# A change to a kernel

A Trainium2 kernel in raw Bass. Each change is traced through the code before it is run; then its result is given, and at the end why.

## The inputs

From the reference program:

~~~python
D_MODEL = 1024
BATCH = 1
SEQ = 512
DEPTH = 2
CTX_LEN = 256
GRID_W = 64
N_MIXERS = 4
GROUP_W = D_MODEL // N_MIXERS
D_MIX = GROUP_W * N_MIXERS
HEAD_DIM = 64
HG_DK = 64
HG_DV = 64
HG_HEADS = GROUP_W // HG_DV
HG_CHUNK = 64
GA_HEADS = GROUP_W // HEAD_DIM
GA_KV = GA_HEADS // 2
DF_V = 64
DF_QK = DF_V // 2
DF_HEADS = GROUP_W // DF_V
WN_HEADS = GROUP_W // HEAD_DIM
WN_KV = WN_HEADS // 2
WINDOW = 128
Q_BLOCK = 128
ROPE_THETA = 10000.0
LN_EPS = 1e-5
RMS_EPS = 1e-6
IN_WIDTHS = (
    HG_HEADS * HG_DK, HG_HEADS * HG_DV, HG_HEADS * HG_DK, HG_HEADS * HG_DK,
    GA_HEADS * HEAD_DIM, GA_KV * HEAD_DIM, GA_KV * HEAD_DIM,
    DF_HEADS * 2 * DF_QK, DF_HEADS * 2 * DF_QK, DF_HEADS * DF_V,
    WN_HEADS * HEAD_DIM, WN_KV * HEAD_DIM, WN_KV * HEAD_DIM,
    D_MIX,
)
IN_WIDTH = sum(IN_WIDTHS)
SPLIT_AT = tuple(int(v) for v in np.cumsum(IN_WIDTHS)[:-1])
DEPTH_2 = 1
MIX_W = D_MODEL // N_MIXERS
N_Q_HEADS = MIX_W // HEAD_DIM
N_KV_HEADS = 2
GMLP_GROUPS = 4
def setup_inputs(seed=0):
    out = dict(first_inputs(seed))
    for name, value in second_inputs(seed + 1).items():
        if name != "x":
            out[name + "_2"] = value
    return out
def setup_inputs(seed=0):
    import zlib
    import numpy as np
    out = dict(_drawn_inputs(seed))
    spreads = {}
    factors = {'ctx': 2.81,
     'b_ada': 4.551,
     'hg_lb_logits': 8.0,
     'hg_norm_g': 23.847,
     'ga_q_norm_g': 27.336,
     'ga_k_norm_g': 26.377,
     'df_lambda': 5.825,
     'df_subln_g': 35.593,
     'wn_sink': 64.0}
    for name, (base, spread) in spreads.items():
        noise = np.random.default_rng([zlib.crc32(name.encode()), seed]).standard_normal(out[name].shape)
        drawn = base * np.exp(spread * noise) if base else spread * noise
        out[name] = __import__('jax').numpy.asarray(drawn.astype(out[name].dtype))
    for name, factor in factors.items():
        out[name] = (out[name] * factor).astype(out[name].dtype)
    return out
~~~

## The kernel

This version passes the check below. Parts that the changes do not touch are left out, as marked.

~~~python
import math
from contextlib import ExitStack
import numpy as np
import concourse.bass as bass
from concourse import mybir
from concourse.alu_op_type import AluOpType as ALU
F32 = mybir.dt.float32
U8 = mybir.dt.uint8
I32 = mybir.dt.int32
F32R = mybir.dt.float32r
ACT = mybir.ActivationFunctionType
AX = mybir.AxisListType.X
P = 128
D = 1024
KT = D // P
SEQ, CTX = 512, 256
TOK = SEQ + CTX
LT, CT = SEQ // P, CTX // P
TT = LT + CT
DEPTH = 2
GRID_W = 64
HD = 64
DQ = 32
NH, NKV = 4, 2
IN_W = 3840
C_AQ, C_AI, C_FF, C_FB, C_B, C_C, C_CV, C_D, C_G = 0, 256, 512, 768, 1024, 1536, 2048, 2304, 2816
N_CMP, CMP_LEN, CMP_STRIDE, CMP_HID = 31, 32, 16, 128
# ... lines 28 to 31 left out
RMS_EPS, LN_EPS = 1e-6, 1e-5
ALPHA = (2.0 * DEPTH) ** 0.25
SLOT = 1024
N_SLOTS = 6
ARENA = 50632
LOG_FLOOR = 1e-19
N_LEVELS = 9
FIRST_STATE = 7
FM2 = (768, 896, 1548, 1804, 1676, 1932, 2316, 2572, 2444, 2700, 2060, 2188)
N1, N2, BS, CB, CW, SW, BG = 0, 8, 16, 20, 22, 84, 90
BRANCHES = ("cmp", "sel", "win")
# ... lines 43 to 47 left out
class Steps:
    def __init__(self, sem):
        self.sem, self.count, self.value, self.counted = sem, 0, {}, False
# ... lines 51 to 57 left out
    def at(self, *name):
        assert name in self.value or not self.counted, name
        return self.sem, self.value.get(name, 1)
    def now(self):
        return self.sem, self.count
class Loads:
    def __init__(self, sem):
        self.sem, self.count, self.value, self.counted = sem, 0, {}, False
# ... lines 66 to 72 left out
    def at(self, *name):
        assert name in self.value or not self.counted, name
        return self.sem, self.value.get(name, 1)
    def now(self):
        return self.sem, self.count
class Weights:
    def __init__(self, slots, sems):
        self.slots, self.sems = slots, sems
        self.source, self.dims, self.place, self.split = [], [], {}, []
    def add(self, key, source, dims, split=False):
        self.place[key] = len(self.source)
        self.source.append(source)
        self.dims.append(dims)
        self.split.append(split)
# ... lines 87 to 89 left out
    def view(self, *key):
        return self.view_of(self.place[key])
    def landed(self, *key):
        n = self.place[key]
        return self.sems[n % N_SLOTS], 16 * (n // N_SLOTS + 1)
    def number(self, *key):
        return self.place[key]
def alongside(main, n_main, filler, n_filler):
    done = 0
    for i, _ in enumerate(main):
        while done * n_main < (i + 1) * n_filler:
            if next(filler, None) is None:
                break
            done += 1
    for _ in filler:
        pass
def run(stream):
    for _ in stream:
# ... lines 108 to 113 left out
    return ap.rearrange("p (n s h) -> p n s h", s=2, h=h)
# ... lines 115 to 124 stand in the diff
    def wide(key, w, k):
        ring.add(key, w[k * P:(k + 1) * P, :].rearrange("p (k n) -> p k n", k=1), (1, D), True)
    for n in range(4):
        rows(("ada", 0, n), a["w_ada"][0], 512 * n, 512)
    for l in range(DEPTH):
        w = a["w_in"][l]
        for t in range(2):
# ... lines 132 to 142 stand in the diff
        if l < DEPTH - 1:
            for l_, n in later_ada(l):
                rows(("ada", l_, n), a["w_ada"][l_], 512 * n, 512)
# ... lines 146 to 166 left out
def build(nc, a, out):
    ctx = ExitStack()
    with ctx:
        def sem(name):
            return ctx.enter_context(nc.semaphore(name))
        base = ctx.enter_context(nc.sbuf_tensor("arena", [P, ARENA], F32))
        arena_at = nc.sbuf_base - 4 * ARENA
        def part(start, n):
            return nc.alloc_sbuf_tensor_at(f"part_{start}_{n}", [P, n], F32R, offset=arena_at + 4 * start)[:]
        def parts(start, count, n):
            return [part(start + i * n, n) for i in range(count)]
        class Region:
            def __init__(self, start, size):
                self.start, self.size, self.at = start, size, 0
            def reset(self):
                self.at = 0
            def cut(self, *dims):
                n = int(np.prod(dims))
                assert self.at + n <= self.size, (self.at, n, self.size)
                ap = base[:, self.start + self.at:self.start + self.at + n]
                self.at += n
                if len(dims) == 2:
                    return ap.rearrange("p (a b) -> p a b", a=dims[0])
                if len(dims) == 3:
                    return ap.rearrange("p (a b c) -> p a b c", a=dims[0], b=dims[1])
                return ap
            def cut_at(self, at, *dims):
                self.at = at
                return self.cut(*dims)
        at = 0
        regions = []
        for size in (6144, 17152, 4608, 6144, 7680, N_SLOTS * SLOT, 2760):
            regions.append(Region(at, size))
            at += size
        assert at == ARENA, at
        R_HT, R_WORK, R_V, R_G, R_QK, R_RING, R_TMP = regions
        def tile(name, shape, dt=F32):
            return ctx.enter_context(nc.sbuf_tensor(name, [P] + shape, dt))
        ident = tile("ident", [P])
        level_mask = tile("level_mask", [7, P], U8)
        cos64, sin64 = tile("cos64", [LT, HD]), tile("sin64", [LT, HD])
# ... lines 208 to 212 left out
        ada_t = tile("ada_t", [DEPTH, 24, 2])
# ... lines 214 to 223 left out
        def bank(b):
            return psum[:, b, :]
        slots = [R_RING.cut(SLOT) for _ in range(N_SLOTS)]
        ring = Weights(slots, [sem(f"weights_{i}") for i in range(N_SLOTS)])
        list_weights(ring, a)
        stage = R_TMP.cut(P)
# ... lines 230 to 238 stand in the diff
        gain_b = R_TMP.cut(384)
        t_small = R_TMP.cut(3, 24)
        stage_x = [base[:, R_WORK.start + i * D:R_WORK.start + (i + 1) * D] for i in range(TT)]
# ... lines 242 to 251 stand in the diff
        queries_t, heads_t = R_V.cut_at(0, 2, 256), R_V.cut(2, 256)
        o_bcd = R_WORK.cut_at(R_WORK.size - TT * D, TT * 768).rearrange("p (m n) -> p m n", m=TT)
# ... lines 254 to 310 left out
        def steps(name):
            every_steps.append(Steps(sem(name)))
            return every_steps[-1]
        def loads(name):
            every_steps.append(Loads(sem(name)))
# ... lines 316 to 319 left out
        stage_ended = steps("stage_ended")
        mm_done, turn_done = steps("products_by_pe"), steps("transposes_by_pe")
        scan_mm, att_mm = steps("scan_products_by_pe"), steps("attention_products_by_pe")
# ... lines 323 to 328 stand in the diff
        lam_act, lam_dve = steps("lambda_by_act"), steps("lambda_by_dve")
        pad_pool = steps("pads_cleared_by_pool")
        qt_act, ot_act = steps("queries_turned_by_act"), steps("heads_read_by_act")
# ... lines 332 to 345 left out
        hi_act, lo_dve = steps("high_parts_by_act"), steps("low_parts_by_dve")
        xhi_act, xlo_dve = steps("data_high_by_act"), steps("data_low_by_dve")
# ... lines 348 to 351 left out
        def last_q_of(l):
            return TT if l < DEPTH - 1 else LT
        def hg_tiles(l):
            spans = [(0, SEQ), (SEQ, TOK)]
            out_ = [("q", s, t0, t1) for s, (t0, t1) in enumerate(spans[0:2 if l < DEPTH - 1 else 1])]
            return out_ + [(name, s, t0, t1) for name in ("f", "b") for s, (t0, t1) in enumerate(spans)]
# ... lines 358 to 369 left out
        def state_terms(l, j):
            terms = [(e_s[FIRST_STATE % 2][:, 0, j * P:(j + 1) * P], states[:, STATE_AT["pair"] + (j ^ 1), :])]
            if j < LT:
                terms.append((e_s[(FIRST_STATE + 1) % 2][:, 0, j * P:(j + 1) * P], states[:, STATE_AT["half"] + (1 - j // 2), :]))
                for d in range(2):
                    terms.append((e_q[:, d, j * P:(j + 1) * P], states[:, STATE_AT["context"] + d, :]))
# ... lines 376 to 381 stand in the diff
        def raw_turn(l, tag, m):
            return {"b": 0, "c": TT, "d": 2 * TT}[tag] + m
        def raw_user(l, n):
            tag = "bcd"[n // TT]
# ... lines 386 to 392 stand in the diff
                return rows_dve.at("k", tag, l, m)
# ... lines 394 to 506 left out
        def tensor_program(pe):
# ... lines 508 to 546 left out
            def product_tile(tag, l, m, b, lhs, kt, last, c0, c1, first):
                for k in range(kt):
                    if first and k % 2 == 0:
                        pe.wait_ge(*ring.landed(tag, l, k // 2))
                    mm = pe.matmul(bank(b)[:, c0:c1], lhs[:, k, m * P:(m + 1) * P], ring.view(tag, l, k // 2)[:, k % 2, c0:c1],
                                   start=k == 0, stop=k == kt - 1)
                    if last and k % 2:
# ... lines 554 to 559 stand in the diff
                        pe.wait_ge(*ring.landed(tag, l, k // 2))
                    mm = pe.matmul(bank(b), lhs[:, k, m * P:(m + 1) * P], ring.view(tag, l, k // 2)[:, k % 2, :], start=k == 0, stop=k == KT - 1)
                    if last and k % 2:
                        mm.then_inc(mm_done(("weights", ring.number(tag, l, k // 2))), 1)
                    if k == KT - 1 and not last:
                        mm.then_inc(mm_done(("tile", tag, l, m)), 1)
                    if k % 2:
                        yield True
# ... lines 568 to 578 stand in the diff
            def scan(l, t):
                banks = scan_banks(l)
                def level_mm(level, keys, queries, evacuated):
                    for g in range(0, scan_groups(l), 2):
# ... lines 583 to 585 left out
                        for j in range(lo_tile, hi_tile):
                            for hh in range(2):
                                rows, cols = slice(64 * hh, 64 * hh + 64), slice(j * P, (j + 1) * P)
# ... lines 589 to 650 left out
            def turn_keys(l, tag, m):
                n_q, n_k, d, _ = HEADS[tag]
# ... lines 653 to 658 left out
            def stream(l, t):
                tiles = stream_tiles(t)
                for p, (tag, m) in enumerate(tiles):
# ... lines 662 to 668 stand in the diff
                    yield True
                for tag, m in tiles[-2:]:
                    turn_keys(l, tag, m)
            def gate_and_ada(l):
# ... lines 673 to 678 stand in the diff
                    yield from ada(later_ada(l))
# ... lines 680 to 691 left out
            def scores(l, k):
# ... lines 693 to 698 left out
                lo, hi = columns(kind, m)
# ... lines 700 to 782 left out
            def layer_end(l):
                last_q = last_q_of(l)
# ... lines 785 to 807 left out
                if l < DEPTH - 1:
                    pe.wait_ge(*tail_dve.at("z", l, last_q - 1))
                    modulate(l + 1, last_q - 1, z[:, last_q - 1, :])
            def layer(l):
                for t in range(2):
# ... lines 813 to 819 stand in the diff
                layer_end(l)
# ... lines 821 to 829 left out
            def feature_mm(i, b):
                open_bank(b)
                pe.wait_ge(*ring.landed("fm", i))
# ... lines 833 to 927 left out
            def product_3(dst, hi, lo, x_hi_, x_lo_, first, last):
                pe.matmul(dst, lo, x_hi_, start=first, stop=False)
                pe.matmul(dst, hi, x_lo_, start=False, stop=False)
                return pe.matmul(dst, hi, x_hi_, start=False, stop=last)
# ... lines 932 to 1013 left out
        def scalar_program(act):
            def copy(dst, src):
                return act.activation(dst, src, ACT.Copy)
# ... lines 1017 to 1019 left out
            def ada(parts_):
                for p, (l, n) in enumerate(parts_):
                    if (l, n) == (0, 4):
                        act.wait_ge(*rows_pool.at("q", "d", 0, TT - 1))
                    act.wait_ge(*mm_done.at("weights", ring.number("ada", l, n, KT // 2 - 1)))
                    if p >= 2:
                        act.wait_ge(*turn_done.at("ada", *parts_[p - 2]))
                    copy(raw[n % 2], bank(0)).then_inc(ada_act(("row", l, n)), 1)
                    yield True
# ... lines 1029 to 1043 stand in the diff
                act.wait_ge(*scan_dve.at("inputs", l, t))
                act.activation(f_s[:], f_s[:], ACT.Ln).then_inc(scan_act(("ln", l, t)), 1)
            def scan(l, t):
# ... lines 1047 to 1066 left out
                def read_states(use, n, first):
                    act.wait_ge(*scan_mm.at("state", l, t, *use))
                    for hh in range(2):
                        rows, cols = slice(64 * hh, 64 * hh + 64), slice(64 * hh, 64 * hh + 64)
                        x = copy(states[rows, first:first + n, cols], bank(banks[("state",) + use])[rows, 0:n * P].rearrange("p (j n) -> p j n", n=P)[:, :, cols])
                    x.then_inc(scan_act(("state", l, t) + use), 1)
                for g in range(scan_groups(l)):
                    lo_tile, hi_tile = group_tiles(g)
                    act.wait_ge(*scan_mm.at("level", l, t, -1, g))
                    copy(att[:, g % 2, lo_tile:hi_tile, :],
                         bank(banks["level", -1, g])[:, 0:(hi_tile - lo_tile) * P].rearrange("p (j n) -> p j n", n=P)).then_inc(scan_act(("base", l, t, g)), 1)
# ... lines 1078 to 1080 left out
                for level in range(FIRST_STATE + 1):
# ... lines 1082 to 1087 stand in the diff
                    yield True
                act.wait_ge(*scan_dve.at("update", l, t, N_LEVELS - 1))
                act.activation(e_q, f_s[:, :, 0:SEQ], ACT.Exp)
                act.activation(e_k, r_s[:, :, SEQ:TOK], ACT.Exp).then_inc(scan_act(("e context", l, t)), 1)
# ... lines 1092 to 1096 left out
                read_rows(("context",), 2 * CT, ROWS_AT["context"])
                read_states(("half",), 2, STATE_AT["half"])
# ... lines 1099 to 1104 stand in the diff
                yield True
            def turn_keys(l, tag, m):
                n_q, n_k, d, _ = HEADS[tag]
# ... lines 1108 to 1111 left out
                    keys_act(("k", tag, l, m)), 1)
# ... lines 1113 to 1118 stand in the diff
                    act.wait_ge(*product_ready(tag, l, m, TT - 1))
                    if tag in ("ai", "cv"):
                        copy((v_a if tag == "ai" else v_c)[:, m, :], ps[:, 0:256]).then_inc(rows_act(("row", tag, l, m)), 1)
                    else:
                        n_q, n_k, d, _ = HEADS[tag]
                        n = (n_q + n_k) * d
                        c0 = 0 if m < last_q_of(l) else n_q * d
# ... lines 1126 to 1211 left out
            def layer_end(l):
                last_q = last_q_of(l)
# ... lines 1214 to 1222 left out
                for m in range(last_q):
                    if m + 2 < last_q:
                        turn_y(l, m + 2)
                        if m + 3 < last_q:
                            gate_y(l, m + 3)
# ... lines 1228 to 1233 stand in the diff
                for t in range(2):
# ... lines 1235 to 1241 stand in the diff
                layer_end(l)
                stage_end(5 + 4 * l)
            def rms_turned(which, gain_at):
# ... lines 1245 to 1252 left out
                for m in range(LT):
                    act.wait_ge(*turn_done.at("xn", which, m, 0))
                    for j in range(4):
                        y = act.activation(xn_t[:, j, m * P:(m + 1) * P], bank(4 + (2 * m) % 4)[:, j * P:(j + 1) * P], ACT.Copy,
                                           scale=cols_b[:, gain_at + j:gain_at + j + 1])
# ... lines 1258 to 1372 left out
            def hidden_layer():
# ... lines 1374 to 1386 left out
                for f in range(-1, FT):
                    if f >= 0:
                        split_weights(SPLIT_MLP, FT + f + 1)
                    if f + 1 < FT:
                        act.wait_ge(*mlp_dve.at("hid", f + 1))
                        if f + 1 >= 2:
                            act.wait_ge(*mm_done.at("read", ("mlp2", f - 1)))
                        copy(hid_pairs[(f + 1) % 2][0], hid[:, f + 1, :]).then_inc(xhi_act(("hid", f + 1)), 1)
# ... lines 1395 to 1402 left out
            run(ada([(0, n) for n in range(4)]))
# ... lines 1404 to 1409 stand in the diff
            block_2_inputs()
# ... lines 1411 to 1417 left out
        def vector_program(dve):
# ... lines 1419 to 1421 left out
            def rstd(v, scale, eps, r, tmp, job, name=None):
                dve.tensor_scalar(v, v, scale, eps, ALU.mult, ALU.add).then_inc(job(), 1)
# ... lines 1424 to 1436 left out
            def ada(parts_):
                for l, n in parts_:
                    yield True
                    dve.wait_ge(*turn_done.at("ada", l, n))
                    bias = cols_a[:, 24 + 24 * l + 4 * n:24 + 24 * l + 4 * n + 4]
# ... lines 1442 to 1444 left out
                    dve.tensor_tensor(sums, sums, bc(bias, 2, [P, 4, 2]), ALU.add).then_inc(ada_dve(("sum", l, n)), 1)
                    if n == 3:
                        dve.wait_ge(*ada_dve.now())
                        dve.tensor_scalar(ada_t[:, l, 8:16, :], ada_t[:, l, 8:16, :], 1.0, None, ALU.add).then_inc(ada_dve(("scale", l)), 1)
# ... lines 1449 to 1464 stand in the diff
                        continue
                    d, k = (0, kf_s) if name == "f" else (1, kb_s)
                    dve.tensor_scalar(f_s[:, d, t0:t1], f_s[:, d, t0:t1], lb1m[:, l, d, t:t + 1], lb[:, l, d, t:t + 1], ALU.mult, ALU.add).then_inc(scan_dve(), 1)
                    dve.wait_ge(*scan_dve.now())
                    dve.tensor_scalar(k[:, t0:t1], f_s[:, d, t0:t1], -1.0, 1.0, ALU.mult, ALU.add).then_inc(scan_dve(), 1)
                    names = [("inputs", l, t)] if (name, s) == ("b", 1) else []
                    dve.tensor_scalar(f_s[:, d, t0:t1], f_s[:, d, t0:t1], LOG_FLOOR, None, ALU.max).then_inc(scan_dve(*names), 1)
            def scan(l, t):
                banks = scan_banks(l)
                nq = TOK if l < DEPTH - 1 else SEQ
                def decays(level):
                    h, n = 1 << level, TOK if level < 8 else SEQ
                    E = e_s[level % 2]
                    sf, sb = halves(f_s[:, 0, 0:n], h), halves(f_s[:, 1, 0:n], h)
                    rf, rb = halves(r_s[:, 0, 0:n], h), halves(r_s[:, 1, 0:n], h)
                    ek = halves(E[:, 1, 0:n], h)
                    w, m = n // (2 * h), min(n, nq)
                    dve.wait_ge(*scan_act.at("e", l, t, level))
                    dve.tensor_tensor(rf[:, :, 0], rf[:, :, 0], sf[:, :, 1, h - 1:h].to_broadcast([P, w, h]), ALU.add).then_inc(scan_dve(), 1)
                    dve.tensor_tensor(rb[:, :, 1], rb[:, :, 1], sb[:, :, 0, 0:1].to_broadcast([P, w, h]), ALU.add).then_inc(scan_dve(), 1)
                    dve.wait_ge(*scan_dve.now())
                    dve.tensor_tensor(sf[:, :, 1], sf[:, :, 1], sf[:, :, 0, h - 1:h].to_broadcast([P, w, h]), ALU.add).then_inc(scan_dve(), 1)
                    dve.tensor_tensor(sb[:, :, 0], sb[:, :, 0], sb[:, :, 1, 0:1].to_broadcast([P, w, h]), ALU.add).then_inc(scan_dve(("update", l, t, level)), 1)
                    dve.tensor_tensor(E[:, 0, 0:m], E[:, 0, 0:m], q_s[:, 0:m], ALU.mult).then_inc(scan_dve(), 1)
                    dve.tensor_tensor(ek[:, :, 0], ek[:, :, 0], halves(kf_s[:, 0:n], h)[:, :, 0], ALU.mult).then_inc(scan_dve(), 1)
                    dve.tensor_tensor(ek[:, :, 1], ek[:, :, 1], halves(kb_s[:, 0:n], h)[:, :, 1], ALU.mult).then_inc(scan_dve(("e", l, t, level)), 1)
                dve.wait_ge(*scan_dve.now())
                dve.tensor_tensor(e_s[1][:, 1, 0:nq], kf_s[:, 0:nq], kb_s[:, 0:nq], ALU.add).then_inc(scan_dve(("k", l, t)), 1)
                yield True
                decays(0)
                yield True
                for level in range(N_LEVELS):
                    if level < N_LEVELS - 1:
                        decays(level + 1)
                    for g in range(scan_groups(l) if level < FIRST_STATE else 0):
                        lo_tile, hi_tile = group_tiles(g)
                        n = hi_tile - lo_tile
                        dve.wait_ge(*scan_mm.at("level", l, t, level, g))
                        if level == 0:
                            dve.wait_ge(*scan_act.at("base", l, t, g))
                        else:
                            dve.wait_ge(*scan_dve.at("level", l, t, level - 1, g))
                        dve.copy_predicated(att[:, g % 2, lo_tile:hi_tile, :], bc(level_mask[:, level, :], 1, [P, n, P]),
                                            bank(banks["level", level, g])[:, 0:n * P].rearrange("p (j n) -> p j n", n=P)).then_inc(scan_dve(("level", l, t, level, g)), 1)
                    yield True
                dve.wait_ge(*scan_act.at("e context", l, t))
                dve.tensor_tensor(e_k[:, 0, :], e_k[:, 0, :], kf_s[:, SEQ:TOK], ALU.mult).then_inc(scan_dve(), 1)
                dve.tensor_tensor(e_k[:, 1, :], e_k[:, 1, :], kb_s[:, SEQ:TOK], ALU.mult).then_inc(scan_dve(), 1)
                dve.tensor_tensor(e_q, e_q, bc(q_s[:, 0:SEQ], 1, [P, 2, SEQ]), ALU.mult).then_inc(scan_dve(("context", l, t)), 1)
                yield True
                yield True
                yield True
            def head_rows(l, tag, m):
# ... lines 1518 to 1542 left out
                if m < LT:
# ... lines 1544 to 1554 left out
                    dve.wait_ge(*job.now())
# ... lines 1556 to 1567 stand in the diff
            def settle(l, k):
                kind, m, e = attention_steps(l)[k]
                col = stats[:, 8 * (k % 40):8 * (k % 40) + 8]
                lo, hi = columns(kind, m)
                w = weights_of(l, k)
                dve.wait_ge(*soft_act.at("p", l, k, 1))
                if kind == "c":
# ... lines 1575 to 1579 left out
                    dve.scalar_tensor_tensor(w[:, 0, lo:hi], w[:, 1, lo:hi], col[:, 5:6], w[:, 0, lo:hi], ALU.mult, ALU.add).then_inc(soft_dve(("w", l, k)), 1)
# ... lines 1581 to 1591 left out
            def row_max(l, k):
                kind, m, e = attention_steps(l)[k]
                col = stats[:, 8 * (k % 40):8 * (k % 40) + 8]
                lo, hi = columns(kind, m)
# ... lines 1596 to 1706 left out
            def layer_end(l):
# ... lines 1708 to 1721 left out
                for n in range(2):
                    for m in range(last_q):
# ... lines 1724 to 1729 left out
                        dve.tensor_tensor(zz, bank(m % 4), gate_bc[:, 0 if m < LT else 1, 512 * n:512 * n + 512], ALU.mult).then_inc(tail_dve(("read", l, n, m)), 1)
                        dve.wait_ge(*tail_dve.now())
                        dve.scalar_tensor_tensor(zz, xs[:, m, 512 * n:512 * n + 512], ALPHA, zz, ALU.mult, ALU.add).then_inc(tail_dve(), 1)
                        dve.wait_ge(*tail_dve.now())
                        dve.bn_stats(st[:, 6 * n:6 * n + 6], zz).then_inc(tail_dve(), 1)
                        if n == 1:
# ... lines 1736 to 1739 left out
                            dve.tensor_scalar(z[:, m, :], z[:, m, :], st[:, 12:13], st[:, 14:15], ALU.subtract, ALU.mult).then_inc(tail_dve(), 1)
                            dve.wait_ge(*tail_dve.now())
# ... lines 1742 to 1747 stand in the diff
                            turn_y(l, m + 2)
# ... lines 1749 to 1755 stand in the diff
                dve.tensor_scalar(neg_sinks[:], sinks[:], -1.0, None, ALU.mult).then_inc(lam_dve(), 1)
# ... lines 1757 to 1760 left out
                dve.tensor_tensor(lam[:, 4:5], lam[:, 3:4], lam[:, 2:3], ALU.subtract).then_inc(lam_dve(), 1)
                dve.wait_ge(*lam_dve.now())
                dve.tensor_scalar(lam[:, 5:6], lam[:, 4:5], -lam_init, None, ALU.add).then_inc(lam_dve(("lam", l)), 1)
                for t in range(2):
# ... lines 1765 to 1771 stand in the diff
                layer_end(l)
# ... lines 1773 to 1843 left out
                        dve.tensor_tensor(z_pad[:, c, CONV_K - 1:], z_pad[:, c, CONV_K - 1:], ca, ALU.mult).then_inc(fm_dve(("gated", i)), 1)
# ... lines 1845 to 1847 left out
                        dve.tensor_tensor(s_pad[:, c, SCONV_K - 1:], s_pad[:, c, SCONV_K - 1:], ps, ALU.mult).then_inc(fm_dve(("gated", i), ("read", i)), 1)
# ... lines 1849 to 1948 left out
            def hidden_layer():
# ... lines 1950 to 1957 left out
                for f in range(-1, FT):
                    if f >= 0:
                        split_weights(SPLIT_MLP, FT + f + 1)
                    if f + 1 < FT:
                        hi, lo = hid_pairs[(f + 1) % 2]
                        split_data(hi, lo, hid[:, f + 1, :], "hid", f + 1)
                for m in range(LT):
                    for half in range(2):
                        cols = slice(half * 512, half * 512 + 512)
# ... lines 1967 to 1976 left out
            dve.tensor_tensor(sm[:, 1, :], lg[:, 0, :], sm[:, 0, :], ALU.subtract).then_inc(setup_dve(), 1)
            dve.tensor_tensor(sm[:, 2, :], lg[:, 1, :], sm[:, 0, :], ALU.subtract).then_inc(setup_dve(("shifted",)), 1)
            dve.wait_ge(*setup_act.at("exp"))
            dve.tensor_tensor(sm[:, 3, :], sm[:, 1, :], sm[:, 2, :], ALU.add).then_inc(setup_dve(), 1)
# ... lines 1981 to 1986 left out
            dve.tensor_scalar(lb1m[:], lb[:], -1.0, 1.0, ALU.mult, ALU.add).then_inc(setup_dve(("lb",)), 1)
# ... lines 1988 to 1994 stand in the diff
            block_2_inputs()
# ... lines 1996 to 2132 left out
    last = np.arange(N_CMP) * CMP_STRIDE + CMP_LEN - 1
# ... lines 2134 to 2153 left out
~~~

## The check

Each version is built for the chip and then run in the instruction-level simulator with its race detector on. The run must end, and the outputs must be finite and agree with the reference within bounds. A version can fail by a data race, a semaphore race, a deadlock, NaN or inf, wrong values, a read of memory that it has not written, or a refusal by the build. The simulator fills memory that was never written with NaN and refuses most reads of bytes that still belong to an earlier tile. The race detector takes semaphore waits and drains, with what follows from them, as order. Queue order serves between TensorE's matmuls and transposes, except in the row-tile case below; on another engine it does not order a compute instruction's write after an earlier compute instruction's read, whatever the distance. It also counts as data races, when nothing orders them, two engines on one PSUM bank and 32-partition quadrant, reads included; two matmuls from different row tiles of one tiling mode into one bank and quadrant; and two Pool instructions in which different Q7 cores both read or both write the same 16 partitions, the cores being counted from each operand's start partition. A wait on an engine's compute instruction covers its earlier compute instructions. Most reads of SBUF or PSUM bytes last written under another tensor's name are refused, padding included.

## Change 1, to the kernel above

~~~diff
--- before.py
+++ after.py
@@ -115,10 +115,10 @@
 def later_ada(l):
     return [(l, 4), (l, 5)] + [(l + 1, n) for n in range(6)]
 def list_weights(ring, a):
-    def rows(key, w, c0, n):
+    def rows(key, w, c0, n, per=2):
         v = w.rearrange("(k p) n -> p k n", p=P)
-        for i in range(KT // 2):
-            ring.add(key + (i,), v[:, 2 * i:2 * i + 2, c0:c0 + n], (2, n))
+        for i in range(KT // per):
+            ring.add(key + (i,), v[:, per * i:per * i + per, c0:c0 + n], (per, n))
     def cols(key, w, c0, split=False):
         v = w.rearrange("(k p) n -> p k n", p=P)
         ring.add(key, v[:, :, c0:c0 + P], (KT, P), split)
@@ -132,11 +132,11 @@
             for name, c in (("q", C_AQ), ("f", C_FF), ("b", C_FB)):
                 cols(("hg", l, t, name), w, c + P * t)
             if t == 0:
-                rows(("ai", l), w, C_AI, 256)
+                rows(("ai", l), w, C_AI, 256, 4)
                 rows(("b", l), w, C_B, 512)
                 rows(("c", l), w, C_C, 512)
             else:
-                rows(("cv", l), w, C_CV, 256)
+                rows(("cv", l), w, C_CV, 256, 4)
                 rows(("d", l), w, C_D, 512)
         rows(("g0", l), w, C_G, 512)
         rows(("g1", l), w, C_G + 512, 512)
@@ -230,9 +230,12 @@
         levels_wide = base[:, R_QK.start:R_QK.start + 7 * P].rearrange("p (l n) -> p l n", l=7)
         h_t = R_HT.cut(KT, TOK)
         gated = R_G.cut(TT, D)
-        q_b, q_c, q_d = R_QK.cut(TT, 256), R_QK.cut(TT, 256), R_QK.cut(TT, 256)
-        k_b, k_c, k_d = R_QK.cut(1, TOK), R_QK.cut(2, TOK), R_QK.cut(1, TOK)
-        v_a, v_b, v_c, v_d = R_V.cut(TT, 256), R_V.cut(TT, P), R_V.cut(TT, 256), R_V.cut(TT, P)
+        q_b, q_c, k_b, k_c = R_QK.cut(TT, 256), R_QK.cut(TT, 256), R_QK.cut(1, TOK), R_QK.cut(2, TOK)
+        q_d_at = R_QK.start + R_QK.at
+        q_d, k_d = R_QK.cut(TT, 256), R_QK.cut(1, TOK)
+        v_a, v_b = R_V.cut(TT, 256), R_V.cut(TT, P)
+        v_c_at = R_V.start + R_V.at
+        v_c, v_d = R_V.cut(TT, 256), R_V.cut(TT, P)
         R_TMP.reset()
         raw = [R_TMP.cut(512), R_TMP.cut(512)]
         t_cos, t_sin = R_TMP.cut(512), R_TMP.cut(512)
@@ -242,10 +245,24 @@
         f_s, r_s = R_WORK.cut(2, TOK), R_WORK.cut(2, TOK)
         e_s = [R_WORK.cut(2, TOK), R_WORK.cut(2, TOK)]
         att = R_WORK.cut(2, TT, P)
-        key_rows, states = R_WORK.cut(TT + LT + 2 * CT, P), R_WORK.cut(TT + 4, P)
+        states = R_WORK.cut(TT + 4, P)
+        key_rows_at = R_WORK.start + R_WORK.at
+        key_rows = R_WORK.cut(TT + LT + 2 * CT, P)
         e_q, e_k = R_WORK.cut(2, SEQ), R_WORK.cut(2, CTX)
-        R_WORK.cut(2 * TT * SEQ + 2 * CT * CTX - (4 * TT + LT + 2 * CT + 4) * P - 2 * TOK)
-        q_s, kf_s, kb_s, o_a = R_WORK.cut(TOK), R_WORK.cut(TOK), R_WORK.cut(TOK), R_WORK.cut(TT, 256)
+        free_at = R_WORK.start + R_WORK.at
+        R_WORK.cut(SLOT)
+        q_s, kf_s, kb_s = R_WORK.cut(TOK), R_WORK.cut(TOK), R_WORK.cut(TOK)
+        o_a_at = R_WORK.start + R_WORK.at
+        o_a = R_WORK.cut(TT, 256)
+        h_hi = part(R_HT.start, KT * TOK).rearrange("p (k t) -> p k t", k=KT)
+        h_lo = part(R_G.start, KT * TOK).rearrange("p (m k n) -> p m k n", m=TT, k=KT)
+        h_lo_tiles = [ap.rearrange("p (k n) -> p k n", k=KT) for ap in parts(R_G.start, TT, D)]
+        h_rows = gated.rearrange("p m (k n) -> p m k n", k=KT)
+        ring_lo = [part(R_RING.start + i * SLOT, SLOT) for i in range(N_SLOTS)]
+        hi_slots = {"free": part(free_at, SLOT), "o": part(o_a_at, SLOT),
+                    "q0": part(q_d_at, SLOT), "q1": part(q_d_at + SLOT, SLOT),
+                    "v0": part(v_c_at, SLOT), "v1": part(v_c_at + SLOT, SLOT),
+                    "s0": part(key_rows_at, SLOT), "s1": part(key_rows_at + SLOT, SLOT), "s2": part(key_rows_at + 2 * SLOT, SLOT)}
         R_WORK.reset()
         prob = R_WORK.cut(3, 2, TOK)
         prob_t = R_WORK.cut(8, TOK)
@@ -323,6 +340,7 @@
         setup_act, setup_dve = steps("setup_by_act"), steps("setup_by_dve")
         ada_act, ada_dve = steps("ada_rows_by_act"), steps("ada_columns_by_dve")
         h_act, h_dve = steps("modulated_by_act"), steps("modulated_by_dve")
+        whole_dve = steps("data_made_whole_by_dve")
         rows_act, rows_dve, rows_pool = steps("rows_read_by_act"), steps("heads_by_dve"), steps("context_queries_by_pool")
         keys_act = steps("keys_turned_by_act")
         scan_act, scan_dve, scan_pool = steps("scan_by_act"), steps("scan_by_dve"), steps("scan_cleared_by_pool")
@@ -376,6 +394,24 @@
             return terms
         def stream_tiles(t):
             return [(tag, m) for tag in (("ai", "b", "c") if t == 0 else ("cv", "d")) for m in range(TT)]
+        def input_blocks(l, t):
+            names = (("ai", 2), ("b", 4), ("c", 4)) if t == 0 else (("cv", 2), ("d", 4))
+            return [("hg", l, t, name) for name in "qfb"] + [(name, l, i) for name, n in names for i in range(n)]
+        HI_PLACES = (("free", "o", "v0", "v1", "q0", "q1", "free", "o", "v0", "v1", "q0", "q1", "v0"),
+                     ("free", "q0", "q1", "s0", "s1", "s2", "free", "s0", "s1"))
+        SPLIT_BEFORE = ({1: (6,), 2: (7,), 3: (8,), 6: (9, 10), 12: (11, 12)}, {1: (5,), 2: (6,), 6: (7, 8)})
+        SPLIT_WITH = (5, 4)
+        def block_before(l, t, j):
+            place = HI_PLACES[t][j]
+            earlier = [input_blocks(l, t)[i] for i in range(j) if HI_PLACES[t][i] == place]
+            if t == 1 and j == 0:
+                earlier = [input_blocks(l, 0)[i] for i in range(13) if HI_PLACES[0][i] == place]
+            return earlier[-1] if earlier else None
+        def input_parts(key):
+            n = ring.number(*key)
+            t = 1 if key[0] in ("cv", "d") or key[0] == "hg" and key[2] == 1 else 0
+            hi = hi_slots[HI_PLACES[t][input_blocks(key[1], t).index(key)]]
+            return [ap.rearrange("p (k n) -> p k n", k=ring.dims[n][0]) for ap in (hi, ring_lo[n % N_SLOTS])]
         HEADS = {"b": (NH, NKV, HD, True), "c": (8, 8, DQ, False), "d": (NH, NKV, HD, False)}
         WIDTH = {"ai": 256, "b": 512, "c": 512, "cv": 256, "d": 512, "g0": 512, "g1": 512, "out0": 512, "out1": 512,
                  "gmlp": 512, "q": 256, "kv": 512, "ng": P}
@@ -386,7 +422,7 @@
             return l, tag, n % TT
         def product_ready(tag, l, m, last):
             if m == last:
-                return mm_done.at("weights", ring.number(tag, l, KT // 2 - 1))
+                return mm_done.at("weights", ring.number(tag, l, 1 if tag in ("ai", "cv") else KT // 2 - 1))
             return mm_done.at("tile", tag, l, m)
         def keys_ready(tag, l, m):
             if m < LT or HEADS[tag][3]:
@@ -554,6 +590,21 @@
                         mm.then_inc(mm_done(("weights", ring.number(tag, l, k // 2))), 1)
                 if not last:
                     mm.then_inc(mm_done(("tile", tag, l, m)), 1)
+            def product_of_parts(tag, l, m, b, last, c0, c1, first):
+                per = SLOT // WIDTH[tag]
+                for k in range(KT):
+                    key = (tag, l, k // per)
+                    hi, lo = input_parts(key)
+                    if first and k % per == 0:
+                        pe.wait_ge(*lo_dve.at(key))
+                    x_hi_, w_hi, w_lo = h_hi[:, k, m * P:(m + 1) * P], hi[:, k % per, c0:c1], lo[:, k % per, c0:c1]
+                    pe.matmul(bank(b)[:, c0:c1], h_lo[:, m, k, :], w_hi, start=k == 0, stop=False)
+                    pe.matmul(bank(b)[:, c0:c1], x_hi_, w_lo, start=False, stop=False)
+                    mm = pe.matmul(bank(b)[:, c0:c1], x_hi_, w_hi, start=False, stop=k == KT - 1)
+                    if last and k % per == per - 1:
+                        mm.then_inc(mm_done(("weights", ring.number(*key))), 1)
+                if not last:
+                    mm.then_inc(mm_done(("tile", tag, l, m)), 1)
             def product_pieces(tag, l, m, b, lhs, last, first):
                 for k in range(KT):
                     if first and k % 2 == 0:
@@ -568,11 +619,12 @@
             def scan_inputs(l, t):
                 for name, s, t0, t1 in hg_tiles(l):
                     if s == 0:
-                        pe.wait_ge(*ring.landed("hg", l, t, name))
+                        pe.wait_ge(*lo_dve.at(("hg", l, t, name)))
                     last = (name, s) not in [(x[0], x[1] - 1) for x in hg_tiles(l)]
                     open_bank(s)
+                    hi, lo = input_parts(("hg", l, t, name))
                     for k in range(KT):
-                        mm = pe.matmul(bank(s)[:, 0:t1 - t0], ring.view("hg", l, t, name)[:, k, :], h_t[:, k, t0:t1], start=k == 0, stop=k == KT - 1)
+                        mm = product_3(bank(s)[:, 0:t1 - t0], hi[:, k, :], lo[:, k, :], h_hi[:, k, t0:t1], h_lo[:, t0 // P:t1 // P, k, :], k == 0, k == KT - 1)
                     names = [("hg", l, t, name, s)] + ([("weights", ring.number("hg", l, t, name))] if last else [])
                     mm.then_inc(mm_done(*names), 1)
                     bank_free(s, [scan_dve.at("q", l, t, s) if name == "q" else scan_act.at(name, l, t, s)])
@@ -662,7 +714,7 @@
                     b = m % 2
                     open_bank(b)
                     c0 = 256 if tag in HEADS and m >= last_q_of(l) else 0
-                    product_tile(tag, l, m, b, h_t, KT, m == TT - 1, c0, WIDTH[tag], m == 0)
+                    product_of_parts(tag, l, m, b, m == TT - 1, c0, WIDTH[tag], m == 0)
                     bank_free(b, [rows_act.at("row", tag, l, m)])
                     if p >= 2 and tiles[p - 2][0] in HEADS:
                         turn_keys(l, *tiles[p - 2])
@@ -673,6 +725,8 @@
                 for tag in ("g0", "g1"):
                     for m in range(last_q_of(l)):
                         open_bank(0)
+                        if tag == "g0":
+                            pe.wait_ge(*whole_dve.at("h", l, m))
                         yield from product_pieces(tag, l, m, 0, h_t, m == last_q_of(l) - 1, m == 0)
                         bank_free(0, [gate_act.at("row", tag, l, m)])
                 if l < DEPTH - 1:
@@ -813,7 +867,8 @@
                     scan_inputs(l, t)
                     beside = stream(l, t)
                     next(beside)
-                    alongside(scan(l, t), 14, beside, 20 if t == 0 else 13)
+                    next(beside)
+                    alongside(scan(l, t), 14 if t == 0 else 9, beside, 18 if t == 0 else 11)
                     stage_end(2 + 4 * l + t)
                 alongside(attend(l), len(attention_steps(l)) + 4, gate_and_ada(l), 8 * last_q_of(l) + (16 if l < DEPTH - 1 else 0))
                 stage_end(4 + 4 * l)
@@ -1029,15 +1084,27 @@
                     yield True
             def modulate(l, m):
                 act.wait_ge(*turn_done.at("x", l, m, 0))
+                v, b = 0 if m < LT else 1, 4 + (2 * m) % 4
+                for j in range(4):
+                    x = act.activation(h_rows[:, m, j, :], bank(b)[:, j * P:(j + 1) * P], ACT.Identity,
+                                       bias=ada_t[:, l, j, v:v + 1], scale=ada_t[:, l, 8 + j, v:v + 1])
+                x.then_inc(h_act(("h", l, m)), 1)
+            def split_rows(l, m):
                 if l > 0:
                     act.wait_ge(*product_ready("out1", l - 1, m, last_q_of(l - 1) - 1))
-                v, b = 0 if m < LT else 1, 4 + (2 * m) % 4
-                for j in range(4):
-                    x = act.activation(h_t[:, j, m * P:(m + 1) * P], bank(b)[:, j * P:(j + 1) * P], ACT.Identity,
-                                       bias=ada_t[:, l, j, v:v + 1], scale=ada_t[:, l, 8 + j, v:v + 1])
-                x.then_inc(h_act(("h", l, m)), 1)
+                act.wait_ge(*h_act.at("h", l, m))
+                act.wait_ge(*h_dve.at("h", l, m))
+                copy(h_hi[:, :, m * P:(m + 1) * P], h_rows[:, m]).then_inc(xhi_act(("h", l, m)), 1)
+            def split_input(l, t, j):
+                key = input_blocks(l, t)[j]
+                act.wait_ge(*ring.landed(*key))
+                if block_before(l, t, j) is not None:
+                    act.wait_ge(*mm_done.at("weights", ring.number(*block_before(l, t, j))))
+                copy(input_parts(key)[0], ring.view(*key)).then_inc(hi_act((key,)), 1)
             def scan_inputs(l, t):
-                for name, s, t0, t1 in hg_tiles(l):
+                for n, (name, s, t0, t1) in enumerate(hg_tiles(l)):
+                    if n < SPLIT_WITH[t]:
+                        split_input(l, t, n + 1)
                     act.wait_ge(*mm_done.at("hg", l, t, name, s))
                     dst = q_s[:, t0:t1] if name == "q" else f_s[:, 0 if name == "f" else 1, t0:t1]
                     act.activation(dst, bank(s)[:, 0:t1 - t0], ACT.Sigmoid).then_inc(scan_act((name, l, t, s)), 1)
@@ -1082,6 +1149,8 @@
                     exps(level + 1)
                     if level == FIRST_STATE:
                         act.wait_ge(*scan_pool.at("states", l, t))
+                        if t == 1:
+                            act.wait_ge(*mm_done.at("weights", ring.number("d", l, KT // 2 - 1)))
                         for g in range(scan_groups(l) // 2):
                             lo_tile, hi_tile = group_tiles(2 * g)
                             read_rows(("pair", g), hi_tile - lo_tile, ROWS_AT["pair"] + lo_tile)
@@ -1099,6 +1168,8 @@
                 yield True
                 read_states(("context",), 2, STATE_AT["context"])
                 yield True
+                if t == 0:
+                    act.wait_ge(*mm_done.at("weights", ring.number("b", l, 2)))
                 for j in range(last_q_of(l)):
                     act.wait_ge(*scan_mm.at("o", l, t, j))
                     copy(o_a[:, j, t * P:(t + 1) * P], bank(banks["o", j])[:, 0:P]).then_inc(scan_act(("o", l, t, j)), 1)
@@ -1113,6 +1184,8 @@
             def stream(l, t):
                 tiles = stream_tiles(t)
                 for p, (tag, m) in enumerate(tiles):
+                    for j in SPLIT_BEFORE[t].get(p, ()):
+                        split_input(l, t, j)
                     if p >= 2 and tiles[p - 2][0] in HEADS:
                         turn_keys(l, *tiles[p - 2])
                     ps = bank(m % 2)
@@ -1228,6 +1301,8 @@
                 if l < DEPTH - 1:
                     for m in range(last_q):
                         modulate(l + 1, m)
+                        split_rows(l + 1, m)
+                    split_input(l + 1, 0, 0)
             def layer(l):
                 act.wait_ge(*lam_dve.at("sums", l))
                 act.activation(lam[:, 2:4], lam[:, 0:2], ACT.Exp).then_inc(lam_act(("exp", l)), 1)
@@ -1235,7 +1310,10 @@
                     scan_inputs(l, t)
                     beside = stream(l, t)
                     next(beside)
-                    alongside(scan(l, t), 14, beside, 20 if t == 0 else 13)
+                    next(beside)
+                    alongside(scan(l, t), 14 if t == 0 else 9, beside, 18 if t == 0 else 11)
+                    if t == 0:
+                        split_input(l, 1, 0)
                     stage_end(2 + 4 * l + t)
                 alongside(attend(l), len(attention_steps(l)) + 4, gate_and_ada(l), 8 * last_q_of(l) + (16 if l < DEPTH - 1 else 0))
                 stage_end(4 + 4 * l)
@@ -1404,6 +1482,8 @@
             act.wait_ge(*ada_dve.at("scale", 0))
             for m in range(TT):
                 modulate(0, m)
+                split_rows(0, m)
+            split_input(0, 0, 0)
             stage_end(1)
             layer(0)
             layer(1)
@@ -1449,16 +1529,27 @@
                     yield True
             def modulate(l, m):
                 dve.wait_ge(*turn_done.at("x", l, m, 1))
-                if l > 0:
-                    dve.wait_ge(*product_ready("out1", l - 1, m, last_q_of(l - 1) - 1))
                 v, b = 0 if m < LT else 1, 4 + (2 * m + 1) % 4
                 for j in range(4):
                     k = 4 + j
-                    x = dve.tensor_scalar(h_t[:, k, m * P:(m + 1) * P], bank(b)[:, j * P:(j + 1) * P], ada_t[:, l, 8 + k, v:v + 1], ada_t[:, l, k, v:v + 1], ALU.mult, ALU.add)
+                    x = dve.tensor_scalar(h_rows[:, m, k, :], bank(b)[:, j * P:(j + 1) * P], ada_t[:, l, 8 + k, v:v + 1], ada_t[:, l, k, v:v + 1], ALU.mult, ALU.add)
                 x.then_inc(h_dve(("h", l, m)), 1)
+            def split_rows(l, m):
+                dve.wait_ge(*xhi_act.at("h", l, m))
+                dve.tensor_tensor(h_lo_tiles[m], h_rows[:, m], h_t[:, :, m * P:(m + 1) * P], ALU.subtract).then_inc(xlo_dve(("h", l, m)), 1)
+            def whole_rows(l, m):
+                cols = slice(m * P, (m + 1) * P)
+                dve.tensor_tensor(h_t[:, :, cols], h_t[:, :, cols], h_rows[:, m], ALU.add).then_inc(whole_dve(("h", l, m)), 1)
+            def split_input(l, t, j):
+                key = input_blocks(l, t)[j]
+                hi, lo = input_parts(key)
+                dve.wait_ge(*hi_act.at(key))
+                dve.tensor_tensor(lo, ring.view(*key), hi.bitcast(F32), ALU.subtract).then_inc(lo_dve((key,)), 1)
             def scan_inputs(l, t):
                 tiles = hg_tiles(l)
-                for name, s, t0, t1 in tiles:
+                for n, (name, s, t0, t1) in enumerate(tiles):
+                    if n < SPLIT_WITH[t]:
+                        split_input(l, t, n + 1)
                     dve.wait_ge(*scan_act.at(name, l, t, s))
                     if name == "q":
                         dve.tensor_tensor(q_s[:, t0:t1], q_s[:, t0:t1], bank(s)[:, 0:t1 - t0], ALU.mult).then_inc(scan_dve(("q", l, t, s)), 1)
@@ -1556,12 +1647,17 @@
                     dve.tensor_tensor(placed(tag, q_dst), in_groups(t_cos[:, 0:nq]), in_groups(t_sin[:, 0:nq]), ALU.add).then_inc(job(), 1)
                     dve.tensor_tensor(r[:, nq:n], t_cos[:, nq:n], t_sin[:, nq:n], ALU.add).then_inc(job(("k", tag, l, m)), 1)
             def stream(l, t):
-                for tag, m in stream_tiles(t):
+                for p, (tag, m) in enumerate(stream_tiles(t)):
+                    for j in SPLIT_BEFORE[t].get(p, ()):
+                        split_input(l, t, j)
                     if tag in HEADS:
                         head_rows(l, tag, m)
                     yield True
             def gate_and_ada(l):
-                for _ in range(8 * last_q_of(l)):
+                whole_rows(l, 0)
+                for i in range(8 * last_q_of(l)):
+                    if i % 4 == 0 and i // 4 + 1 < last_q_of(l):
+                        whole_rows(l, i // 4 + 1)
                     yield True
                 if l < DEPTH - 1:
                     yield from ada(later_ada(l))
@@ -1742,6 +1838,8 @@
                             dve.tensor_tensor(z[:, m, :], z[:, m, :], ln_g, ALU.mult).then_inc(tail_dve(), 1)
                             dve.wait_ge(*tail_dve.now())
                             dve.tensor_tensor(z[:, m, :], z[:, m, :], ln_b, ALU.add).then_inc(tail_dve(("z", l, m)), 1)
+                            if l < DEPTH - 1 and m >= 2:
+                                split_rows(l + 1, m - 2)
                             if l < DEPTH - 1 and m >= 1:
                                 modulate(l + 1, m - 1)
                         elif m + 2 < last_q:
@@ -1749,7 +1847,10 @@
                             if m + 3 < last_q:
                                 gate_y(l, m + 3)
                 if l < DEPTH - 1:
+                    split_rows(l + 1, last_q - 2)
                     modulate(l + 1, last_q - 1)
+                    split_rows(l + 1, last_q - 1)
+                    split_input(l + 1, 0, 0)
             def layer(l):
                 lam_init = 0.8 - 0.6 * math.exp(-0.3 * l)
                 dve.wait_ge(*gains.at("all", l))
@@ -1765,7 +1866,10 @@
                     scan_inputs(l, t)
                     beside = stream(l, t)
                     next(beside)
-                    alongside(scan(l, t), 14, beside, 20 if t == 0 else 13)
+                    next(beside)
+                    alongside(scan(l, t), 14 if t == 0 else 9, beside, 18 if t == 0 else 11)
+                    if t == 0:
+                        split_input(l, 1, 0)
                     stage_end(2 + 4 * l + t)
                 alongside(attend(l), len(attention_steps(l)) + 4, gate_and_ada(l), 8 * last_q_of(l) + (16 if l < DEPTH - 1 else 0))
                 stage_end(4 + 4 * l)
@@ -1988,7 +2092,11 @@
             run(ada([(0, n) for n in range(4)]))
             dve.wait_ge(*ada_dve.now())
             for m in range(TT):
+                if m >= 1:
+                    split_rows(0, m - 1)
                 modulate(0, m)
+            split_rows(0, TT - 1)
+            split_input(0, 0, 0)
             stage_end(1)
             layer(0)
             layer(1)
~~~

### Trace

1. Hunks in order.
- `list_weights`: `rows` gains `per`; "ai" and "cv" become two blocks of (4, 256), 1024 elements each.
- R_QK and R_V cuts: split so that `q_d_at` and `v_c_at` are known; in R_QK the order changes too.
- R_WORK: `states` before `key_rows`, the slack becomes one `SLOT`; new aliases `h_hi`, `h_lo`, `h_lo_tiles`, `h_rows`, `ring_lo`, `hi_slots`.
- New semaphore `whole_dve`.
- Tables `input_blocks`, `HI_PLACES`, `SPLIT_BEFORE`, `block_before`, `input_parts`; `product_ready` index 1 for "ai" and "cv".
- PE: `product_of_parts`, three-product `scan_inputs`, a wait on `whole_dve`, new pacing.
- ACT: `modulate` writes `h_rows`; `split_rows`, `split_input`, two waits in `scan`.
- DVE: `modulate` writes `h_rows`; `split_rows`, `whole_rows`, `split_input`; calls in `layer_end` and at the start.

2. Space. R_WORK: `f_s`, `r_s` 3072, `e_s` 3072 (6144), `att` 1536 (7680), `states` 1280 (8960), `key_rows` 14*128 = 1792 (10752), `e_q`, `e_k` 1536 (12288), free 1024 (13312), `q_s`, `kf_s`, `kb_s` 2304 (15616), `o_a` 1536 (17152). The region is 17152, an exact fit. The old slack 6144+1024-4608-1536 was also 1024. In R_QK, `q_d` starts at 5376, and q0, q1 end at 7424 of 7680. In R_V, v0, v1 run 2304 to 4352 of 4608. s0 to s2 run 8960 to 12032, inside `key_rows`, `e_q` and `e_k`. Space closes.

3. Ring and hi slots at t=0. The blocks are hg q, f, b (0 to 2), ai (3, 4), b (5 to 8), c (9 to 12). `SPLIT_WITH` 5 splits 1 to 5 during `scan_inputs`; layer 1 has five `hg_tiles`, so n reaches 4. Before p=1, block 6 needs ring slot and "free" of block 0; before p=2, 7 needs 1; before p=3, 8 needs 2. All three were consumed in `scan_inputs`. Before p=6, blocks 9 and 10 need 3 and 4, whose last use is the ai m=5 product at p=5. Before p=12, blocks 11 and 12 need ring 5 and 6 and hi q1 and v0 (5 and 8), last used at p=11. No cycle.

4. Slots at t=1. Places are free, q0, q1, s0, s1, s2, free, s0, s1. Does `block_before` miss q0 at j=1, last used by c1 of t=0? It returns None, but ACT has by then read the row of c m=5 after `product_ready`, which is c's last product, so a wait on PE covers it. Before p=6, d2 and d3 reuse s0 and s1 after the cv products at p=5. Closed.

5. Does `key_rows` in t=1 overwrite weights still in use? ACT at level 7 waits on `ring.number("d", l, KT // 2 - 1)`. By hand: two tiles are emitted first, ten yields remain; the filler pace is 11 per 9 main steps, so after eight main steps `done` reaches 10. The d products are all issued before the level-7 step, and no PE instruction ahead of them needs that ACT step. For t=0, `o_a` waits on b block 2, the user of "o". No deadlock here.

6. Ring reuse: `split_input` on DVE writes `lo` over the ring slot after `hi_act`, so the ACT read of the same slot is covered. The reload of the slot hangs on `mm_done` "weights", and PE waited on `lo_dve` before that product. Ordered. The read `hi.bitcast(F32)` is of the part tensor that ACT wrote, so bytes and name agree.

7. `split_rows` ordering at start: DVE runs `modulate(0, 0)`; at m=1 `split_rows(0, 0)` waits on `xhi_act.at("h", 0, 0)`. ACT's `split_rows(0, 0)` waits on `h_act` and `h_dve` for m=0, both already issued. Last trip: `split_rows(0, 5)` after the loop, then `split_input(0, 0, 0)`. At `layer_end` DVE runs `split_rows(1, m - 2)` after z m, with `modulate(1, m - 2)` issued one trip earlier. Order is sound. PE's first wait, `lo_dve.at(("hg", l, t, name))`, stands behind all `split_rows` on DVE, so it covers `xlo_dve`.

8. Whole rows: DVE finishes stream t=1 after the last d row, so PE has finished reading `h_hi` and `h_lo`. PE waits `whole_dve` at each g0 tile; DVE issues row 1 at i=0, row 2 at i=4, row 5 at i=16, always a tile ahead. ACT overwrites `gated[m]` only after that product. Semaphores close.

9. Removed wait in `modulate`: the target moved from `h_t` to `gated[m]`. The transpose of x for row m follows z m, hence out1 m, hence the y transposes of row m. The `h_t` write moved to ACT `split_rows`, which carries the out1 wait. Closed.

10. Names. Who wrote the bytes that the new reads take, and under which name? `h_hi = part(R_HT.start, KT * TOK)` is its own tensor, made by `nc.alloc_sbuf_tensor_at(f"part_{start}_{n}", ...)`. `h_t = R_HT.cut(KT, TOK)` is a view of `base`, named "arena". ACT writes `copy(h_hi[:, :, m * P:(m + 1) * P], h_rows[:, m])`, under part_0_6144. The next access is DVE's `h_rows[:, m], h_t[:, :, m * P:(m + 1) * P], ALU.subtract`, which reads exactly those bytes as "arena". Nothing writes them under "arena" in between. The check says that most reads of bytes last written under another tensor's name are refused. The Trainium skill does not say anything on names.

11. Could another view rescue it? `split_input` uses `hi.bitcast(F32)` on the part; `split_rows` does not. The same mismatch recurs. DVE writes `h_lo_tiles[m]`, six tensors of 1024, and PE reads `h_lo[:, m, k, :]`, one tensor of 6144 at the same start, another name. `whole_rows` reads `h_t` (last written as `h_hi`) and `h_rows` (last written as `h_lo_tiles`). Three places, all on the straight path. The printed lines show no earlier cross-name read that passes: weights land and are read through `base`, and the new parts of slots are read as parts.

12. Operand shapes: `h_lo[:, t0 // P:t1 // P, k, :]` is a [128, 4, 128] moving operand against a 512-wide output, at the limit of one bank. PE pairs F32R with F32R. No fault is seen.

13. Weighing. Slot reuse, pacing and semaphores close. The name mismatch is met on every schedule, first at DVE `split_rows(0, 0)` before layer 0, and then at PE's `h_lo` read. The forecast is a refused read there. The remaining doubt is whether the refusal extends to deliberate aliases of the arena made by `part`; if it does not, nothing else found stops the kernel.

Verdict before the run: it reads memory that it has not written, or goes out of bounds (chance of passing: 42 in 100).

### Result

The version read memory that it had not written, or went out of bounds.

~~~text
RuntimeError: Attempt to read data for sbuf tensor arena (id: 6) accessed memory that's potentially conflicting with
  - part_0_6144_49 (line 175, 
~~~

## Trying a fix

Steps 10 and 11 found it: `arena` is DVE's read of `h_t` in `split_rows`, while `part_0_6144_49` is `h_hi`, allocated at the message's line 175 and written by ACT. The rest is cut off. `h_lo_tiles` against `h_lo`, and both reads in `whole_rows`, need the same cure.

~~~diff
--- before.py
+++ after.py
@@ -257,5 +257,4 @@
         h_hi = part(R_HT.start, KT * TOK).rearrange("p (k t) -> p k t", k=KT)
         h_lo = part(R_G.start, KT * TOK).rearrange("p (m k n) -> p m k n", m=TT, k=KT)
-        h_lo_tiles = [ap.rearrange("p (k n) -> p k n", k=KT) for ap in parts(R_G.start, TT, D)]
         h_rows = gated.rearrange("p m (k n) -> p m k n", k=KT)
         ring_lo = [part(R_RING.start + i * SLOT, SLOT) for i in range(N_SLOTS)]
@@ -1537,8 +1536,8 @@
             def split_rows(l, m):
                 dve.wait_ge(*xhi_act.at("h", l, m))
-                dve.tensor_tensor(h_lo_tiles[m], h_rows[:, m], h_t[:, :, m * P:(m + 1) * P], ALU.subtract).then_inc(xlo_dve(("h", l, m)), 1)
+                dve.tensor_tensor(h_lo[:, m], h_rows[:, m], h_hi.bitcast(F32)[:, :, m * P:(m + 1) * P], ALU.subtract).then_inc(xlo_dve(("h", l, m)), 1)
             def whole_rows(l, m):
                 cols = slice(m * P, (m + 1) * P)
-                dve.tensor_tensor(h_t[:, :, cols], h_t[:, :, cols], h_rows[:, m], ALU.add).then_inc(whole_dve(("h", l, m)), 1)
+                dve.tensor_tensor(h_t[:, :, cols], h_hi.bitcast(F32)[:, :, cols], h_lo.bitcast(F32)[:, m], ALU.add).then_inc(whole_dve(("h", l, m)), 1)
             def split_input(l, t, j):
                 key = input_blocks(l, t)[j]
~~~

High and low parts are now written and read through one tensor each, and the restored sum is written as `arena`, the name under which the gate products read it. Addresses, semaphore counts and space totals stay as they were. The risk is a second fault that the early refusal hid: a left-out read over a borrowed slot, or an ordering gap in the slot reuse. `bitcast` already serves on a rearranged part in `split_input`. Chance of passing: 66 in 100.

The patched version was refused by the build.

~~~text
DOES NOT COMPILE: (TensorTensor: I-13555)Source Kernel "kernel:"File "kernel.py",line 1538 [INTERNAL_ERROR] [NCC_IBIR228] State buffer allocation failed: total size of tensors that need to be allocated in state buffer to execute I-13555 exceeds state buffer per-partition capacity.
Total accessed bytes per partition: 251688
Tensor details:
arena: 202528 Bytes per Partition and total of: 25923584 Bytes in SB
part_0_6144_49: 24576 Bytes per Partition and total of: 3145728 Bytes in SB
part_27904_6144_50: 24576 Bytes per Partition and total of: 3145728 Bytes in SB
SB partition size: 229376
[cut]
~~~

### A second try, on top of the first

The first fault's cause was not refuted; the patch fell short by the build's space limit, so the simulator never ran. For one instruction, I-13555, likely the subtract in `split_rows`, the build sums every named tensor touched: `arena` 202528, `part_0_6144_49` 24576 and `part_27904_6144_50` 24576, with 251688 reported against 229376. The patched sum in `whole_rows` touches the same three. Both need smaller tensors, still with one name per byte. Putting `h_lo_tiles` back is not enough: 202528 + 24576 + 4096 = 231200. With `h_hi` cut into two tensors of 12288 bytes, each instruction touches 218912. PE must then read the low parts through `h_lo_tiles`, one token tile per product in `scan_inputs`, since an operand cannot span six tensors.

~~~diff
--- before.py
+++ after.py
@@ -255,6 +255,6 @@
         o_a_at = R_WORK.start + R_WORK.at
         o_a = R_WORK.cut(TT, 256)
-        h_hi = part(R_HT.start, KT * TOK).rearrange("p (k t) -> p k t", k=KT)
-        h_lo = part(R_G.start, KT * TOK).rearrange("p (m k n) -> p m k n", m=TT, k=KT)
+        h_hi = [ap.rearrange("p (k t) -> p k t", k=KT // 2) for ap in parts(R_HT.start, 2, KT // 2 * TOK)]
+        h_lo_tiles = [ap.rearrange("p (k n) -> p k n", k=KT) for ap in parts(R_G.start, TT, D)]
         h_rows = gated.rearrange("p m (k n) -> p m k n", k=KT)
         ring_lo = [part(R_RING.start + i * SLOT, SLOT) for i in range(N_SLOTS)]
@@ -597,6 +597,6 @@
                     if first and k % per == 0:
                         pe.wait_ge(*lo_dve.at(key))
-                    x_hi_, w_hi, w_lo = h_hi[:, k, m * P:(m + 1) * P], hi[:, k % per, c0:c1], lo[:, k % per, c0:c1]
-                    pe.matmul(bank(b)[:, c0:c1], h_lo[:, m, k, :], w_hi, start=k == 0, stop=False)
+                    x_hi_, w_hi, w_lo = h_hi[k // 4][:, k % 4, m * P:(m + 1) * P], hi[:, k % per, c0:c1], lo[:, k % per, c0:c1]
+                    pe.matmul(bank(b)[:, c0:c1], h_lo_tiles[m][:, k, :], w_hi, start=k == 0, stop=False)
                     pe.matmul(bank(b)[:, c0:c1], x_hi_, w_lo, start=False, stop=False)
                     mm = pe.matmul(bank(b)[:, c0:c1], x_hi_, w_hi, start=False, stop=k == KT - 1)
@@ -624,5 +624,9 @@
                     hi, lo = input_parts(("hg", l, t, name))
                     for k in range(KT):
-                        mm = product_3(bank(s)[:, 0:t1 - t0], hi[:, k, :], lo[:, k, :], h_hi[:, k, t0:t1], h_lo[:, t0 // P:t1 // P, k, :], k == 0, k == KT - 1)
+                        x_hi_ = h_hi[k // 4][:, k % 4, t0:t1]
+                        pe.matmul(bank(s)[:, 0:t1 - t0], lo[:, k, :], x_hi_, start=k == 0, stop=False)
+                        for m in range(t0 // P, t1 // P):
+                            pe.matmul(bank(s)[:, m * P - t0:(m + 1) * P - t0], hi[:, k, :], h_lo_tiles[m][:, k, :], start=False, stop=False)
+                        mm = pe.matmul(bank(s)[:, 0:t1 - t0], hi[:, k, :], x_hi_, start=False, stop=k == KT - 1)
                     names = [("hg", l, t, name, s)] + ([("weights", ring.number("hg", l, t, name))] if last else [])
                     mm.then_inc(mm_done(*names), 1)
@@ -1094,5 +1098,7 @@
                 act.wait_ge(*h_act.at("h", l, m))
                 act.wait_ge(*h_dve.at("h", l, m))
-                copy(h_hi[:, :, m * P:(m + 1) * P], h_rows[:, m]).then_inc(xhi_act(("h", l, m)), 1)
+                for i in range(2):
+                    x = copy(h_hi[i][:, :, m * P:(m + 1) * P], h_rows[:, m, 4 * i:4 * i + 4, :])
+                x.then_inc(xhi_act(("h", l, m)), 1)
             def split_input(l, t, j):
                 key = input_blocks(l, t)[j]
@@ -1536,8 +1542,14 @@
             def split_rows(l, m):
                 dve.wait_ge(*xhi_act.at("h", l, m))
-                dve.tensor_tensor(h_lo[:, m], h_rows[:, m], h_hi.bitcast(F32)[:, :, m * P:(m + 1) * P], ALU.subtract).then_inc(xlo_dve(("h", l, m)), 1)
+                for i in range(2):
+                    ks = slice(4 * i, 4 * i + 4)
+                    x = dve.tensor_tensor(h_lo_tiles[m][:, ks, :], h_rows[:, m, ks, :], h_hi[i].bitcast(F32)[:, :, m * P:(m + 1) * P], ALU.subtract)
+                x.then_inc(xlo_dve(("h", l, m)), 1)
             def whole_rows(l, m):
                 cols = slice(m * P, (m + 1) * P)
-                dve.tensor_tensor(h_t[:, :, cols], h_hi.bitcast(F32)[:, :, cols], h_lo.bitcast(F32)[:, m], ALU.add).then_inc(whole_dve(("h", l, m)), 1)
+                for i in range(2):
+                    ks = slice(4 * i, 4 * i + 4)
+                    x = dve.tensor_tensor(h_t[:, ks, cols], h_hi[i].bitcast(F32)[:, :, cols], h_lo_tiles[m].bitcast(F32)[:, ks, :], ALU.add)
+                x.then_inc(whole_dve(("h", l, m)), 1)
             def split_input(l, t, j):
                 key = input_blocks(l, t)[j]
~~~

The two vector instructions now touch 218912 bytes, below 229376, and every byte of the high and low parts keeps one name from write to read. Semaphore counts stay, each sitting on the last of two instructions. In `scan_inputs` a full-width product opens the bank before the products over 128 columns add to it, and a full-width one closes it. The simulator has not run past the first refusal, so a hidden ordering or name fault remains the main risk. Chance of passing: 68 in 100.

The patched version passed the check.

The passing run, in the simulator and not on a chip, bears out the name fault and the space sum, but proves no hunk alone. The patch only quiets the name check: the same sums are formed at the same addresses. It gives up the single low-part product over several token tiles. The first forecast's "space totals stay as they were" is false for `split_rows`: its sum rose from 202528 + 4096 to 202528 + 24576 + 24576. By the first patch's hunk header, the message's line 1538 is that subtract. The three listed sizes add up to 251680, 8 bytes below the reported 251688, so 218912 is a sum of tensor sizes and may fall short of the build's own total by as little.

## Why change 1 failed

The deciding rule comes from the check: most reads of bytes last written under another tensor's name are refused. Before the change `modulate` wrote and PE read `h_t`, both through `base`, so that write and that read shared one name.

The second refusal has its own rule, from the build's message: the named tensors that one instruction touches must together fit one partition of the state buffer, even where they overlap. That fault came with the first patch and was not hidden by the first refusal.

Only the checker objects to the names. By the skill page on SBUF an operand is a start address with steps and counts, so a name does not reach the chip, and the semaphore already orders the write before the read.

The trace in hindsight. Step 10 decided it, and step 11 named the other places. The recount gives 17152 for R_WORK, 7424 and 4352 for the slot ends, and ten stream steps by the eighth main step.

The first result settles step 13's doubt: the refusal does extend to deliberate aliases made by `part`.

The patched version keeps `h_lo_tiles` and has PE read through it, and `whole_rows` reads both parts under their own names. Whether either old read would be refused alone was not run.

Step 2 counted space only by region. The build also counts by instruction, which the first patch ran into.

Steps 5, 6, 8 and 9 rested partly on left-out lines of the scan, the weight loads, the gate and the layer end. The passing run found no fault there.

To carry over. When a change lays a second named tensor over existing SBUF bytes, list for each read the name of the last writer of those bytes. Most reads under one name of bytes last written under another are refused, whichever name is the older, even where semaphores order the two. Then add up the full sizes of the tensors that each instruction names, since overlapping ones are counted in full, and compare the sum with the size of one partition.
